# A change to a kernel

A Trainium2 kernel in Tile for eight cores. Each change is traced through the code before it is run; then its result is given, and at the end why.

## The inputs

From the reference program:

~~~python
D_MODEL = 1024
BATCH = 1
SEQ = 256
DEPTH = 1
DEC_BATCH = 1
DEC_SEQ = 2048
PAST_LEN = 256
GRID_W = 64
CONV_DIM = 512
CONV_WIDTH = 31
N_HEADS = 8
QK_NOPE = 64
QK_ROPE = 32
V_DIM = 64
Q_LORA = 256
KV_LORA = 128
N_EXPERTS = 16
EXPERT_FF = 512
EC_FACTOR = 2
ROPE_BASE = 10000.0
Q_BLOCK = 128
EPS = 1e-6
IN_SIZES = (2 * CONV_DIM, Q_LORA, KV_LORA, QK_ROPE, 2 * D_MODEL)
IN_COLS = sum(IN_SIZES)
IN_SPLITS = tuple(int(s) for s in np.cumsum(IN_SIZES)[:-1])
kernel_name = 'hybrid_conformer_mla_ec_moe_diffusion_step'
~~~

The reference program's inputs, by name, type and shape, before any split over the cores:

~~~text
x_prompt: bfloat16 [1, 256, 1024]
x_sample: bfloat16 [1, 2048, 1024]
cache_ckv: bfloat16 [1, 1, 256, 128]
cache_kpe: bfloat16 [1, 1, 256, 32]
c: bfloat16 [1, 1024]
c_ctx: bfloat16 [1024]
w_ada: bfloat16 [1, 1024, 6144]
b_ada: bfloat16 [1, 6144]
norm1: bfloat16 [1, 1024]
w_in: bfloat16 [1, 1024, 3488]
conv_dw: bfloat16 [1, 31, 512]
conv_dw_b: bfloat16 [1, 512]
conv_ln_g: bfloat16 [1, 512]
conv_ln_b: bfloat16 [1, 512]
w_conv_out: bfloat16 [1, 512, 1024]
q_norm: bfloat16 [1, 256]
w_qb: bfloat16 [1, 256, 768]
kv_norm: bfloat16 [1, 128]
w_kvb: bfloat16 [1, 128, 1024]
w_o_mla: bfloat16 [1, 512, 1024]
w_out: bfloat16 [1, 1024, 1024]
norm2: bfloat16 [1, 1024]
w_router: bfloat16 [1, 1024, 16]
w_e_gate: bfloat16 [1, 16, 1024, 512]
w_e_up: bfloat16 [1, 16, 1024, 512]
w_e_down: bfloat16 [1, 16, 512, 1024]
final_norm: bfloat16 [1024]
~~~

## The kernel

This version passes the check below. Parts that the changes do not touch are left out, as marked.

~~~python
import numpy as np
import ml_dtypes
import concourse.bass as bass
from concourse.libnrt import PhysicalAddress
from concourse.replica_groups import get_dma_mask_from_physical, logical_to_physical_core_id
from concourse import mybir
F32 = mybir.dt.float32
F32R = mybir.dt.float32r
F16 = mybir.dt.float16
BF16 = mybir.dt.bfloat16
I32 = mybir.dt.int32
U32 = mybir.dt.uint32
AF = mybir.ActivationFunctionType
OP = mybir.AluOpType
AX = mybir.AxisListType
ALL = ("core_a", "core_b", "hbm")
GROUPS = [list(range(8))]
EPS = 1e-6
def input_shard_spec():
    return {
        "w_ada": (None, None, ALL),
        "b_ada": (None, ALL),
        "w_qb": (None, None, ALL),
        "w_kvb": (None, None, ALL),
        "w_e_gate": (None, ALL, None, None),
        "w_e_up": (None, ALL, None, None),
        "w_e_down": (None, ALL, None, None),
    }
def _tables():
    n, half = 2048, 16
    rows = n // 64
    r = np.repeat(np.arange(rows), 64).astype(np.float32)
    c = np.tile(np.arange(64), rows).astype(np.float32)
    fr = (10000.0 ** (-np.arange(0, half, 2, dtype=np.float32) / half)).astype(np.float32)
    ar, ac = r[:, None] * fr, c[:, None] * fr
    cos = np.concatenate([np.cos(ar), np.cos(ar), np.cos(ac), np.cos(ac)], 1).astype(np.float32)
    sin = np.concatenate([-np.sin(ar), np.sin(ar), -np.sin(ac), np.sin(ac)], 1).astype(np.float32)
    tok = np.concatenate([cos, sin], 1)
    return tok, np.ascontiguousarray(tok.T)
def kernel(tc, ins, outs, dbg=None):
    nc = tc.nc
    P = 128
    tok_np, feat_np = _tables()
    bf = ml_dtypes.bfloat16
    c_tok = nc.inline_tensor(tok_np, name="c_tok")
    c_feat = nc.inline_tensor(feat_np, name="c_feat")
    c_id32 = nc.inline_tensor(np.eye(128, dtype=np.float32), name="c_id32")
    c_id16 = nc.inline_tensor(np.eye(128, dtype=np.float16), name="c_id16")
    c_idbf = nc.inline_tensor(np.eye(128).astype(bf), name="c_idbf")
    msk = np.ones((8, 128, 2), np.float32)
    msk[0, :, 0] = 0.0
    msk[7, :, 1] = 0.0
    c_msk = nc.inline_tensor(msk, name="c_msk")
    tri = np.triu(np.ones((128, 128)), 1).astype(bf)
    ones_ = np.ones((128, 128)).astype(bf)
    blk = np.kron(np.eye(2), np.ones((64, 64))).astype(bf)
    c_tri = nc.inline_tensor(np.concatenate([tri, ones_, blk], 1), name="c_tri")
    sel = np.zeros((128, 2, 128), np.float32)
    sel[0, 0, :] = 1.0
    sel[64, 1, :] = 1.0
    c_sel = nc.inline_tensor(sel.reshape(128, 256), name="c_sel")
    bsel = np.zeros((6, 130), np.float32)
    for a in range(2):
        bsel[3 * a:3 * a + 3, 64 * a:64 * a + 64] = 1.0
        bsel[3 * a:3 * a + 3, 128 + a] = 1.0
    c_bsel = nc.inline_tensor(bsel.astype(bf), name="c_bsel")
    NR = 4
    pst = np.zeros((128, NR), np.int32)
    for i in range(NR):
        pst[:, i] = (np.arange(128) % 64 + 1) << (24 - 6 * i)
    c_pst = nc.inline_tensor(pst, name="c_pst")
    caps = np.tile(np.array([256.0, 32.0], np.float32), (128, 1))
    c_caps = nc.inline_tensor(caps, name="c_caps")
    row = np.zeros((128, 18), np.int64)
    for ch in range(16):
        row[:, ch] = (ch % 2) * 1024 + (ch // 2) * 128 + np.arange(128)
    for ch in range(2):
        row[:, 16 + ch] = ch * 128 + np.arange(128)
    pay = np.stack([row // 64, row % 64], -1).astype(np.float16)
    c_pay = nc.inline_tensor(pay.reshape(128, 36), name="c_pay")
    x_s, x_p = ins["x_sample"], ins["x_prompt"]
    pid = nc.partition_id()
    pid_sp = nc.sync.partition_id()
    left = (pid + 7) % 8
    right = (pid + 1) % 8
    import contextlib
    es = contextlib.ExitStack()
    with es:
        const = es.enter_context(tc.tile_pool(name="const", bufs=1))
        dram = es.enter_context(tc.tile_pool(name="dram", bufs=1, space=bass.MemoryType.DRAM))
        ps = es.enter_context(tc.tile_pool(name="ps", bufs=4, space=bass.MemoryType.PSUM))
        wk = es.enter_context(tc.tile_pool(name="wk", bufs=2))
        arena = es.enter_context(tc.tile_pool(name="arena", bufs=1))
        def A(shape, dt, off, name):
            return arena.tile(shape, dt, name=name, offset=off)
        R2, R3, R4, R5, R6, R7, R8, R9, R10 = 55808, 88064, 103936, 112128, 122304, 135456, 144672, 149792, 157984
        def mmt(shape=None, dt=F32):
            return ps.tile(shape or [P, 512], dt, tag="mm", bufs=4, name="mmt")
        def dump(name, ap, eng=None):
            if dbg is not None and name in dbg:
                (eng or nc.sync).dma_start(dbg[name], ap)
        V, S, G, T = nc.vector, nc.scalar, nc.gpsimd, nc.tensor
        id32 = const.tile([P, P], F32, name="id32")
        id16 = const.tile([P, P], F16, name="id16")
        idbf = const.tile([P, P], BF16, name="idbf")
        vrows = const.tile([64, P], BF16, name="vrows")
        V.memset(vrows[:], 0.0)
        xt = A([P, 3, 1024], BF16, R2, "xt")
        wada = A([P, 8, 768], BF16, R2 + 29568, "wada")
        winA = A([P, 8, 1440], BF16, 0, "winA")
        winG = A([P, 8, 2048], BF16, 23040, "winG")
# ... lines 112 to 114 left out
        nc.sync.dma_start(vrows[8:16, :], ins["c_ctx"][:].rearrange("(k p) -> k p", p=P))
        nc.scalar.dma_start(idbf[:], c_idbf[:, :])
        nc.sync.dma_start(vrows[16:24, :], ins["norm1"][0, :].rearrange("(k p) -> k p", p=P))
        nc.scalar.dma_start(vrows[24:30, :], ins["b_ada"][0, :].rearrange("(k p) -> k p", p=P))
# ... lines 119 to 122 left out
        dwr = const.tile([31, 512], BF16, name="dwr")
        nc.gpsimd.dma_start(dwr[:], ins["conv_dw"][0])
        for k in range(0, 8, 2):
            (nc.sync if k % 4 == 0 else nc.scalar).dma_start(wada[:, k:k + 2, :], wsrc[:, k:k + 2, :])
        nc.sync.dma_start(xt[0:128, 1, :], x_s[0, bass.ds(pid * 256 + 66, 128), :])
        nc.sync.dma_start(xt[62:128, 0, :], x_s[0, bass.ds(pid * 256, 66), :])
        nc.sync.dma_start(xt[0:62, 2, :], x_s[0, bass.ds(pid * 256 + 194, 62), :])
        nc.sync.dma_start(xt[30:62, 0, :], x_p[0, bass.ds(pid * 32, 32), :])
        nc.sync.dma_start(xt[0:15, 0, :], x_p[0, bass.ds(left * 32 + 17, 15), :])
        nc.sync.dma_start(xt[15:30, 0, :], x_p[0, bass.ds(right * 32, 15), :])
# ... lines 133 to 137 left out
        qkg = const.tile([P, 384], BF16, name="qkg")
        nc.sync.dma_start(qkg[:, 0:256], ins["q_norm"][0:1, :].broadcast_to([P, 256]))
        nc.sync.dma_start(qkg[:, 256:384], ins["kv_norm"][0:1, :].broadcast_to([P, 128]))
        rtok = const.tile([P, 3, 64], F32, name="rtok")
        nc.sync.dma_start(rtok[:, 1:3, :], c_tok[bass.ds(pid * 256, 256), :].rearrange("(a p) f -> p a f", p=P))
        V.memset(rtok[:, 0, 0:32], 1.0)
        V.memset(rtok[:, 0, 32:64], 0.0)
        mask = const.tile([P, 2], F32, name="mask")
        nc.sync.dma_start(mask[:], c_msk[bass.ds(pid, 1), :, :].rearrange("o p t -> (o p) t"))
        wkv = const.tile([P, 128], BF16, name="wkv")
        nc.sync.dma_start(wkv[:], ins["w_kvb"][0])
        wqr = const.tile([P, 2, 96], BF16, name="wqr")
        nc.sync.dma_start(wqr[:], ins["w_qb"][0].rearrange("(k p) c -> p k c", p=P))
        cck = const.tile([P, 2, 128], BF16, name="cck")
        nc.sync.dma_start(cck[:], ins["cache_ckv"][0, 0].rearrange("(a p) f -> p a f", p=P))
        ckp = const.tile([P, 2, 32], BF16, name="ckp")
        nc.sync.dma_start(ckp[:], ins["cache_kpe"][0, 0].rearrange("(a p) f -> p a f", p=P))
        for h in range(2):
            nc.sync.dma_start(winA[:, :, 512 - 512 * h:1024 - 512 * h], wisrc[:, :, 512 - 512 * h:1024 - 512 * h])
        rfeat = A([P, 2048], F32, R9, "rfeat")
        nc.sync.dma_start(rfeat[64:128, :], c_feat[:, :])
        wco = A([P, 4, 1024], BF16, R4, "wco")
        for q4 in range(4):
            c0 = 1440 + q4 * 512
# ... lines 162 to 164 left out
        partS = dram.tile([2048, 1024], BF16, name="partS")
        partP = dram.tile([256, 1024], BF16, name="partP")
        zt = const.tile([P, 512], BF16, name="zt")
        V.memset(zt[:], 0.0)
        nc.sync.dma_start(partS[:].rearrange("(p a) (b d) -> p (a b) d", p=P, b=2), zt[:].unsqueeze(1).to_broadcast([P, 32, 512]))
        nc.sync.dma_start(partP[:].rearrange("(p a) (b d) -> p (a b) d", p=P, b=2), zt[:].unsqueeze(1).to_broadcast([P, 4, 512]))
        onesh = const.tile([P, P], F16, name="onesh")
        V.memset(onesh[:], 1.0 / 512)
        onesb = const.tile([P, P], BF16, name="onesb")
        V.memset(onesb[:], 1.0 / 512)
        epst = const.tile([P, 1], F32, name="epst")
        V.memset(epst[:], EPS)
        negh = const.tile([P, 4], F32, name="negh")
        V.memset(negh[:], -0.5)
        pv = mmt([P, 512], BF16)
        T.transpose(pv[:, 0:64], vrows[:], idbf[0:64, 0:64])
        vc = const.tile([P, 64], F32, name="vc")
        V.tensor_copy(vc[:], pv[:, 0:64])
        sg = wk.tile([P, 16], F32, name="sg")
        S.activation(sg[:], vc[:, 0:16], AF.Tanh, scale=0.5)
        sl = wk.tile([P, 16], F32, name="sl")
        V.scalar_tensor_tensor(sl[:], sg[:], 1.0, vc[:, 0:16], OP.add, OP.mult)
        V.tensor_scalar(sl[:], sl[:], 0.5, None, OP.mult)
        st = const.tile([P, 8, 4], F16, name="st")
# ... lines 189 to 195 left out
        mtmp = wk.tile([P, 6, 4], F32, name="mtmp")
        V.tensor_copy(mtmp[:].rearrange("p a b -> p (a b)"), pm[:, 0:24])
        mloc = const.tile([P, 6, 2], F32, name="mloc")
        V.tensor_tensor(mloc[:], mtmp[:, :, 0:2], mtmp[:, :, 2:4], OP.add)
        V.tensor_tensor(mloc[:], mloc[:], vc[:, 24:30].unsqueeze(2).to_broadcast([P, 6, 2]), OP.add)
        mall = const.tile([P, 8, 12], F32, name="mall")
        with tc.collective(replica_groups=GROUPS, shared_outs=[mall[:]], sems=1) as cc:
            (recv,) = cc.sems
            inc = cc.remote_dma_broadcast_einops(mall[:], mloc[:].rearrange("p a b -> p (a b)"), remote_sem=recv, repeat="R p f -> S p R f")
            cc.wait_inc(recv, inc, acquire=[mall[:]])
        ss = const.tile([P, 4], F32, name="ss")
        V.memset(ss[:], 1.0)
        rs = const.tile([P, 4], F32, name="rs")
        xT = A([P, 8, 348], F32, R2 + 18432, "xT")
        xs = [None] * 3
        for t in (1, 0, 2):
            n = 128 if t < 2 else 92
            junk = wk.tile([P, 1024], BF16, name="junk", bufs=1)
            S.activation(junk[0:n, :], xt[0:n, t, :], AF.Square, accum_out=ss[0:n, t:t + 1])
        G.tensor_scalar(rs[:], ss[:], 1.0 / 1024, EPS, OP.mult, OP.add)
        G.tensor_tensor(rs[:], rs[:], negh[:], OP.pow)
        for t in (1, 0, 2):
            n = 128 if t < 2 else 92
            xs[t] = A([P, 1024], F32, R2 + 6144 + t * 4096, f"xs{t}")
            V.tensor_scalar(xs[t][0:n, :], xt[0:n, t, :], rs[0:n, t:t + 1], None, OP.mult)
        for k in range(8):
            px = mmt()
            for t in range(3):
                n = 128 if t < 2 else 92
                T.transpose(px[:, t * 128:t * 128 + n], xs[t][0:n, k * 128:(k + 1) * 128], id32[0:n, 0:n])
            (S.copy if k % 2 else V.tensor_copy)(xT[:, k, :], px[:, 0:348])
        mv = mall[:].rearrange("p r (j w) -> p (r j) w", w=2)
        a1 = const.tile([P, 8, 2], F32, name="a1")
# ... lines 229 to 232 left out
        for k in range(8):
            htmp = wk.tile([P, 288], F32, name="htmp")
            for (a, b, w) in ((0, 62, 1), (62, 348, 0)):
                V.tensor_scalar(hh[:, k, a:b], xT[:, k, a:b], a1[:, k, w:w + 1], sh1[:, k, w:w + 1], OP.mult, OP.add)
            for (a, b, w) in ((30, 62, 1), (62, 318, 0)):
                S.activation(htmp[:, a - 30:b - 30], xT[:, k, a:b], AF.Identity, bias=sh1[:, k, w:w + 1], scale=a1[:, k, w:w + 1])
            G.tensor_tensor(hl[:, k, :], htmp[:], hh[:, k, 30:318], OP.subtract)
        for (a, m) in ((0, 0), (15, 1), (318, 0), (333, 1)):
# ... lines 241 to 243 left out
        TT = ((0, 32), (32, 128), (160, 128))
        kvout = const.tile([32, 160], BF16, name="kvout")
        qs = const.tile([P, 6], F32, name="qs")
        V.memset(qs[:], 1.0)
        qr = const.tile([P, 6], F32, name="qr")
        pqs = [ps.tile([P, 512], F32, tag=tg, bufs=2, name="pq") for tg in ("o", "o", "st")]
        for t, (o, n) in enumerate(TT):
            for k in range(8):
                T.matmul(pqs[t][0:n, 0:416], hh[:, k, 30 + o:30 + o + n], winA[:, k, 1024:1440], start=(k == 0), stop=False)
        qkvs = []
        for t, (o, n) in enumerate(TT):
# ... lines 255 to 259 left out
            junk = wk.tile([P, 1024], BF16, name="junk", bufs=1)
# ... lines 261 to 263 left out
        for t, (o, n) in enumerate(TT):
# ... lines 265 to 273 left out
            ksw = wk.tile([P, 32], F32, name="ksw")
# ... lines 275 to 294 left out
        kvd = dram.tile([32, 8, 160], BF16, name="kvd")
        with tc.collective(replica_groups=GROUPS, shared_outs=[gat[:], kvd[:]], sems=2) as cc:
            s0, s1 = cc.sems
            inc = cc.remote_dma_broadcast_einops(gat[:].rearrange("p r a b -> p r (a b)"), snd[:].rearrange("p a b -> p (a b)"), remote_sem=s0, repeat="R p f -> S p R f")
            inc2 = cc.remote_dma_broadcast_einops(kvd[:], kvout[:], remote_sem=s1, repeat="R p f -> S p R f")
            cc.wait_inc(s0, inc, acquire=[gat[:]])
            cc.wait_inc(s1, inc2, acquire=[kvd[:]])
        pdw = mmt([P, 512], BF16)
        for ch in range(4):
            T.transpose(pdw[:, ch * 32:ch * 32 + 31], dwr[:, ch * 128:(ch + 1) * 128], idbf[0:31, 0:31])
        dwT = const.tile([P, 4, 32], BF16, name="dwT")
        V.tensor_scalar(dwT[:, :, 0:31], pdw[:, 0:128].rearrange("p (a b) -> p a b", a=4)[:, :, 0:31], 0.5, None, OP.mult)
        hgb = const.tile([P, 8], F32, name="hgb")
# ... lines 308 to 316 left out
        for ch in range(4):
# ... lines 318 to 320 left out
            sgb = wk.tile([P, 348], F32, name="sgb", bufs=1)
# ... lines 322 to 327 left out
        def conv_taps():
            for ch in range(4):
                pc = ps.tile([P, 512], F32, tag="o", bufs=2, name="pc")
                for tap in range(31):
                    T.matmul(pc[:, 0:318], diags[ch][:, tap, :], vt[:, ch, tap:tap + 318], start=(tap == 0), stop=(tap == 30))
                    if tap % 4 == 3:
                        yield
                S.activation(cv[:, ch, 0:32], pc[:, 0:32], AF.Identity, bias=vc[:, 30 + ch:31 + ch])
                S.activation(cv[:, ch, 32:288], pc[:, 62:318], AF.Identity, bias=vc[:, 30 + ch:31 + ch])
                V.tensor_copy(cvh[:, ch, :], cv[:, ch, :])
                yield
# ... lines 339 to 362 left out
        mrow = const.tile([P, 2, 48], F32, name="mrow")
        V.tensor_copy(mrow[:], mv.rearrange("p g w -> p w g"))
        t2 = wk.tile([P, 2, 8], F32, name="t2")
# ... lines 366 to 371 left out
        mr = const.tile([96, P], F32, name="mr")
        V.tensor_copy(mr[:], pr[0:96, 0:128])
        mr16 = const.tile([96, P], F16, name="mr16")
        V.tensor_copy(mr16[:], pr[0:96, 0:128])
        mdram = dram.tile([2, 48, P], F32, name="mdram")
        nc.sync.dma_start(mdram[:].rearrange("w g p -> (w g) p"), mr[:])
        mdram16 = dram.tile([2, 48, P], F16, name="mdram16")
        nc.sync.dma_start(mdram16[:].rearrange("w g p -> (w g) p"), mr16[:])
        wq = const.tile([P, 2, 128], BF16, name="wq")
# ... lines 381 to 383 left out
        KA = A([97, 2560], F32R, 0, "KA")
        QA = A([97, 2304], F32R, 10240, "QA")
        ckT = A([P, 256], BF16, 19456, "ckT")
        ckP = A([P, 2, 8, 32], F16, 19968, "ckP")
        VA = A([P, 20, 128], F16, R8, "VA")
# ... lines 389 to 391 left out
        id32r = const.tile([P, P], F32R, name="id32r")
        V.tensor_copy(id32r[:], id32[:])
        one1 = const.tile([P, 1], F32, name="one1")
# ... lines 395 to 406 left out
        def cpr(h, a=0, n=256):
            return ckP[:, h, :, :].rearrange("p a b -> p (a b)")[:, a:a + n]
        QS = QA[:, 0:2048].rearrange("p (b r t) -> p r b t", b=4, r=8)
# ... lines 410 to 425 left out
        def build_q(m):
# ... lines 427 to 434 left out
            if m < 4:
                for r in range(2):
                    (S.copy if r else V.tensor_copy)(QS[0:64, 2 * m + r, :, :], pq[0:64, r * 256:r * 256 + 256].rearrange("p (b t) -> p b t", b=4))
                qm = wk.tile([P, 512], F32, name="qm", bufs=1)
# ... lines 439 to 460 left out
        def gate(j):
            pg = mmt()
            for k in range(8):
                T.matmul(pg[:, 0:288], winG[:, k, j * 128:128 + j * 128], hh[:, k, 30:318], start=(k == 0), stop=(k == 7))
            S.activation((cg if j < 8 else ga)[:, j % 8, :], pg[:, 0:288], AF.Tanh, scale=0.5)
        def wco_unit(j):
            pg = mmt()
            for k in range(4):
                T.matmul(pg[:, 0:288], wco[:, k, j * 128:(j + 1) * 128], cs[:, k, :], start=(k == 0), stop=(k == 3))
            V.scalar_tensor_tensor(cg[:, j, :], cg[:, j, :], 1.0, pg[:, 0:288], OP.add, OP.mult)
# ... lines 471 to 483 left out
        def gates():
            for j in range(16):
                gate(j)
                yield
        def wcos():
            for j in range(8):
                wco_unit(j)
                yield
        def chain(*gens):
            for g in gens:
                yield from g
        def merge(*streams):
            live = [[g, n, 0] for g, n in streams]
            while live:
                st_ = min(live, key=lambda z: z[2] / z[1])
                try:
                    next(st_[0])
                    st_[2] += 1
                except StopIteration:
                    live.remove(st_)
        def view(t_, a, t):
            o, n = TT[t]
            return t_[:, a * o:a * o + a * n].rearrange("p (a f) -> p a f", a=a)
        def pass1(b):
            tiles = range(16, 18) if b == 4 else range(4 * b, 4 * b + 4)
            keysets = [(2304, 256)] if b == 4 else [(i * 512, 512 if i < 4 else 256) for i in range(5)]
            for z in tiles:
                mx = wk.tile([P, 5], F32, name="mx", bufs=3)
# ... lines 512 to 523 left out
        def pass2(b, odst):
            chunks = range(18, 20) if b == 4 else range(18)
            n = 256 if b == 4 else 512
            po = ps.tile([P, 512], F32, tag="o", bufs=2, name="po")
            pend = []
            def pv(last):
                ch, pe, first = pend.pop(0)
                T.matmul(po[:, 0:n], VA[:, ch, :], pe[:, 0:n], start=first, stop=last)
            for i, ch in enumerate(chunks):
                pS = ps.tile([P, 512], F32, tag="st", bufs=2, name="pS")
                T.matmul(pS[:, 0:n], KA[:, ch * 128:(ch + 1) * 128], QA[:, b * 512:b * 512 + n], start=True, stop=True)
                pe = wk.tile([P, 512], F16, name="pe", bufs=4)
# ... lines 536 to 543 left out
        def epilogue(b, n, po, odst):
            nq = n // 128
            srow = wk.tile([65, 512], F32, name="srow", bufs=1)
# ... lines 547 to 551 left out
            rc4 = wk.tile([P, 4], F32, name="rc4")
            V.reciprocal(rc4[:, 0:nq], pr_[:, 0:nq])
            rrep = wk.tile([P, 4, 64], F32R, name="rrep", bufs=1)
# ... lines 555 to 559 left out
            rc = wk.tile([64, 512], F32, name="rc", bufs=1)
# ... lines 561 to 563 left out
        def exchange_o(t):
            src, dst = view(osb, 8, t), view(oal, 8, t)
            with tc.collective(replica_groups=GROUPS, shared_outs=[dst], sems=1) as cc:
                (s0,) = cc.sems
                inc = cc.remote_dma_broadcast_einops(dst, src, remote_sem=s0, rearrange="R p S f -> S p R f")
                cc.wait_inc(s0, inc, acquire=[dst])
        def tail(t):
            o, n = TT[t]
# ... lines 572 to 576 left out
            for g in range(2):
# ... lines 578 to 581 left out
                aog = wk.tile([P, 4, 128], F32, name="aog", bufs=1)
# ... lines 583 to 587 left out
            junk = wk.tile([P, 1024], BF16, name="junk", bufs=1)
            for hf in range(2):
# ... lines 590 to 594 left out
                V.tensor_tensor(x2[0:n, t, c], x2[0:n, t, c], xm[0:n, t, c], OP.add)
                S.activation(junk[0:n, c], x2[0:n, t, c], AF.Square, accum_out=s2[0:n, 2 * t + hf:2 * t + hf + 1])
                yield
            V.tensor_tensor(r2[0:n, t:t + 1], s2[0:n, 2 * t:2 * t + 1], s2[0:n, 2 * t + 1:2 * t + 2], OP.add)
# ... lines 599 to 601 left out
            for g in (0, 1):
                ph = mmt()
                for b in range(4):
                    T.transpose(ph[:, b * 128:b * 128 + n], x2[0:n, t, (g * 4 + b) * 128:(g * 4 + b + 1) * 128], id32[0:n, 0:n])
                p3 = ph[:].rearrange("p (b c) -> p b c", b=4)[:, :, 0:n]
                S.copy(x2T[:, g * 4:g * 4 + 4, 0:n], p3)
                yield
            h2 = A([P, 1024], F32, 47616, f"h2_{t}")
            h2b = wk.tile([P, 1024], BF16, name="h2b", tag="b2k")
            for hf in range(2):
                c = slice(hf * 512, (hf + 1) * 512)
                V.scalar_tensor_tensor(h2[0:n, c], x2[0:n, t, c], r2[0:n, t:t + 1], rowv["A2", w][0:n, c], OP.mult, OP.mult)
                if hf == 0:
                    pl = mmt()
                    for k in range(8):
# ... lines 617 to 619 left out
            lg = wk.tile([P, 16], F32, name="lg")
# ... lines 621 to 623 left out
            nm = wk.tile([P, 2], F32, name="nm")
            V.tensor_reduce(nm[0:n, 0:1], lg[0:n, :], AX.X, OP.max, negate=True)
            ex = wk.tile([P, 16], F32, name="ex")
            S.activation(ex[0:n, :], lg[0:n, :], AF.Exp, bias=nm[0:n, 0:1], accum_out=nm[0:n, 1:2])
            V.reciprocal(nm[0:n, 1:2], nm[0:n, 1:2])
            V.tensor_scalar(ex[0:n, :], ex[0:n, :], nm[0:n, 1:2], None, OP.mult)
            ex3 = wk.tile([P, 16, 3], BF16, name="ex3")
# ... lines 631 to 636 left out
            pt = mmt([P, 1024], BF16)
            T.transpose(pt[0:48, 0:n], ex3[0:n, :, :].rearrange("p a b -> p (a b)"), idbf[0:n, 0:n])
            V.tensor_copy(affT[:, o:o + n], pt[0:48, 0:n])
            yield
        def keep_warm(n):
            pw = mmt()
            for _ in range(n):
                T.matmul(pw[:], id16[:], rowv["g2", 0][:, 0:512], start=True, stop=True)
        def gather_h2(t):
            n = TT[t][1]
            dst = h2dP[:]
            with tc.collective(replica_groups=GROUPS, shared_outs=[dst], sems=1) as cc:
                (s0,) = cc.sems
                inc = cc.remote_dma_broadcast_einops(dst, h2d_in[t][:, :], remote_sem=s0, repeat="R t d -> S (R t) d")
                cc.wait_inc(s0, inc, acquire=[dst])
        def ov(t, b):
            return view(osb, 8, t) if t == 0 else view(osb, 8, t)[:, :, (b % 2) * 64:(b % 2) * 64 + 64]
        def run(g):
            for _ in g:
                pass
        def rest(t):
            yield from tail(t)
            if t == 0:
                gather_h2(t)
            yield
# ... lines 662 to 665 left out
        lp = es.enter_context(tc.tile_pool(name="lp", bufs=1))
        wo = A([P, 4, 1024], BF16, R2, "wo")
        nc.sync.dma_start(wo[:], ins["w_o_mla"][0].rearrange("(k p) c -> p k c", p=P))
        wout = A([P, 8, 1024], BF16, R2 + 8192, "wout")
        nc.sync.dma_start(wout[:], ins["w_out"][0].rearrange("(k p) c -> p k c", p=P))
        xm = A([P, 3, 1024], BF16, R2 + 24576, "xm")
        nc.sync.dma_start(xm[0:32, 0, :], x_p[0, bass.ds(pid * 32, 32), :])
        nc.sync.dma_start(xm[:, 1:3, :], x_s[0, bass.ds(pid * 256, 256), :].rearrange("(a p) f -> p a f", p=P))
        wr = lp.tile([P, 8, 16], BF16, name="wr")
        nc.sync.dma_start(wr[:], ins["w_router"][0].rearrange("(k p) c -> p k c", p=P))
        wr32 = lp.tile([P, 8, 16], F32, name="wr32")
        G.tensor_copy(wr32[:], wr[:])
        wrA = lp.tile([P, 2, 8, 16], F32, name="wrA")
# ... lines 679 to 683 left out
        crow = lp.tile([1, 160], F32, name="crow")
        V.memset(crow[:, 32:160], 1.0)
        V.tensor_copy(crow[:, 0:32], pcs[0:1, 0:32])
        pcs2 = mmt()
        T.matmul(pcs2[:, 0:32], crow[:, 32:160], crow[:, 0:32], start=True, stop=True)
        cstT = lp.tile([P, 32], F32, name="cstT")
        V.tensor_copy(cstT[:], pcs2[:, 0:32])
        rowv = {}
        for (nm, g0, dt, off) in (("g1", 16, F16, R3 + 8192), ("A2", 32, F32, R9), ("B2", 24, F32, R3), ("g2", 40, F16, R9 + 8192)):
            for w in range(2):
                sz = 4096 if dt == F32 else 2048
                rt_ = A([P, 1024], dt, off + w * sz, f"{nm}{w}")
                rowv[nm, w] = rt_
                src = (mdram if dt == F32 else mdram16)[w:w + 1, g0:g0 + 8, :].rearrange("w g p -> w (g p)")
                nc.sync.dma_start(rt_[:], src.broadcast_to([P, 1024]))
        triT = lp.tile([P, 384], BF16, name="triT")
        nc.sync.dma_start(triT[:], c_tri[:, :])
        selT = lp.tile([P, 256], F32, name="selT")
        nc.sync.dma_start(selT[:], c_sel[:, :])
        bselT = lp.tile([6, 130], BF16, name="bselT")
        nc.sync.dma_start(bselT[:], c_bsel[:, :])
        pstT = lp.tile([P, NR], I32, name="pstT")
        nc.sync.dma_start(pstT[:], c_pst[:, :])
        capT = lp.tile([P, 2], F32, name="capT")
        nc.sync.dma_start(capT[:], c_caps[:, :])
        payT = lp.tile([P, 18, 2, 4], F16, name="payT")
        payS = lp.tile([P, 18, 2], F16, name="payS")
# ... lines 711 to 713 left out
        iot = lp.tile([P, 256], F16, name="iot")
        G.iota(iot[:], [[1, 256]], base=0, channel_multiplier=0, allow_small_or_imprecise_dtypes=True)
        Z = A([P, 18, 97], F16, R3 + 12288, "Z")
        G.memset(Z[:], 0.0)
        p1s = chain(pass1(4), pass1(0), pass1(1), pass1(2), pass1(3))
        def take(g, n):
            for _ in range(n):
                try:
                    next(g)
                except StopIteration:
                    return
                yield
        merge((chain(conv_norm(), gates(), wcos()), 29), (take(p1s, 36), 36))
        we = []
        def load_w(e, which):
            off = ((23040, 31232, 39424), (47616, 0, 8192))[e][which]
            nm = ("w_e_gate", "w_e_up", "w_e_down")[which]
            t_ = A([P, 8, 512] if which < 2 else [P, 4, 1024], BF16, off, f"we{e}{which}")
            if e == 1:
                G.tensor_copy(t_[0:6, 0, 0:1], af[:, 0, 0:1])
            nc.sync.dma_start(t_[:], ins[nm][0, e].rearrange("(k p) c -> p k c", p=P))
            return t_
        we.append([load_w(0, i) for i in range(3)])
        fnb = A([P, 1024], BF16, R4 + 28672, "fnb")
        nc.sync.dma_start(fnb[:], ins["final_norm"][:].unsqueeze(0).broadcast_to([P, 1024]))
        osb = A([64, 8 * 288], F16, R4 + 12288, "osb")
        oal = A([64, 8 * 288], F16, R4 + 16896, "oal")
        oap = A([P, 4 * 288], F16, R4 + 21504, "oap")
        mix = A([P, 8, 288], F16, R4 + 23808, "mix")
        x2 = A([P, 3, 1024], F32, R4, "x2")
        s2 = lp.tile([P, 6], F32, name="s2")
        V.memset(s2[:], 1.0)
        r2 = lp.tile([P, 4], F32, name="r2")
        h2d_in = [dram.tile([n, 1024], BF16, name=f"h2d_in{t}") for t, (o, n) in enumerate(TT)]
        h2dS = dram.tile([2048, 1024], BF16, name="h2dS")
        h2dP = dram.tile([256, 1024], BF16, name="h2dP")
        affT = lp.tile([48, 288], BF16, name="affT")
        epi = []
        def flush():
            yield
            while epi:
                yield from epi.pop(0)
        def ex_o(t):
            yield from flush()
            exchange_o(t)
            yield
# ... lines 760 to 763 left out
        merge((pass2(3, ov(2, 3)), 19), (chain(flush(), rest(1)), 22))
        run(ex_o(2))
        run(tail(2))
        nc.sync.dma_start(outs[2][0, 0].rearrange("(r t) f -> t r f", r=8), kvd[:, :, 0:128])
        nc.sync.dma_start(outs[3][0, 0].rearrange("(r t) f -> t r f", r=8), kvd[:, :, 128:160])
        dump("x2", x2[:])
        af = A([6, 8, 288], BF16, R7 + 4608, "af")
        with tc.collective(replica_groups=GROUPS, shared_outs=[af[:], h2dS[0:1024, :], h2dS[1024:2048, :]], sems=3) as cc:
            i0 = cc.remote_dma_broadcast_einops(af[:], affT[:], remote_sem=cc.sems[0], rearrange="R (S a) f -> S a R f")
            cc.wait_inc(cc.sems[0], i0, acquire=[af[:]])
            for t in (1, 2):
                dst = h2dS[(t - 1) * 1024:t * 1024, :]
                i1 = cc.remote_dma_broadcast_einops(dst, h2d_in[t][:, :], remote_sem=cc.sems[t], repeat="R t d -> S (R t) d")
                cc.wait_inc(cc.sems[t], i1, acquire=[dst])
        ye = [None] * 3
        ye[0] = A([P, 2, 1024], BF16, 16384, "ye0")
        we.append([load_w(1, i) for i in range(3)])
        afb = A([P, 8, 288], F32, R2, "afb")
        afh = A([P, 8, 288], BF16, R7, "afh")
        x2r = [[A([P, 512], F32R, ((20480, R3 + 12800)[hf] if t == 0 else R4 + 18432 + (t - 1) * 4096 + hf * 2048), f"x2r{t}{hf}") for hf in range(2)] for t in range(3)]
        for r in range(8):
            pb = mmt()
            T.matmul(pb[:, 0:288], bselT[:, 0:128], af[:, r, :], start=True, stop=True)
            V.tensor_copy(afh[:, r, :], pb[:, 0:288].bitcast(BF16).rearrange("p (f two) -> p f two", two=2)[:, :, 1])
            S.copy(afb[:, r, :], pb[:, 0:288])
        for t in range(3):
            n = TT[t][1]
            for hf in range(2):
                S.copy(x2r[t][hf][0:n, :], x2[0:n, t, hf * 512:(hf + 1) * 512])
        pk = mmt()
        afp = lp.tile([6, 256], BF16, name="afp")
        G.tensor_copy(afp[:].rearrange("p (r t) -> p r t", r=8), af[:, :, 0:32])
        for ch in range(18):
            if ch < 16:
                src = af[:, ch // 2, 32 + (ch % 2) * 128:160 + (ch % 2) * 128]
            else:
                src = afp[:, (ch - 16) * 128:(ch - 15) * 128]
            T.matmul(pk[:, ch * 2:ch * 2 + 2], src, bselT[:, 128:130], start=True, stop=True)
        afk = lp.tile([P, 18, 2], F32, name="afk")
        V.tensor_copy(afk[:].rearrange("p a b -> p (a b)"), pk[:, 0:36])
        lo = lp.tile([P, 2], I32, name="lo")
        V.memset(lo[:], 0)
        cj = A([P, 8, 256], BF16, R2 + 25600, "cj")
        cjp = wk.tile([P, 8, 32], BF16, name="cjp", bufs=1)
        for i in range(NR):
            th = wk.tile([P, 2], I32, name="th")
            V.tensor_tensor(th[:], lo[:], pstT[:, i:i + 1].to_broadcast([P, 2]), OP.add)
            thf = th[:].bitcast(F32)
            cnt = wk.tile([P, 2], F32, name="cnt")
            src = afh if i < 2 else afb
            G.tensor_scalar(cjp[:], src[:, :, 0:32], thf[:, 1:2], None, OP.is_ge)
            V.tensor_scalar(cj[:], src[:, :, 32:288], thf[:, 0:1], None, OP.is_ge, OP.add, accum_out=cnt[:, 0:1])
            V.tensor_reduce(cnt[:, 1:2], cjp[:].rearrange("p a b -> p (a b)"), AX.X, OP.add)
            se = wk.tile([P, 2], BF16, name="se")
            V.tensor_tensor(se[:], cnt[:], capT[:], OP.is_ge)
            pn = mmt()
            T.matmul(pn[:, 0:2], triT[:, 256:384], se[:], start=True, stop=True)
            dl = wk.tile([P, 2], I32, name="dl")
            V.tensor_scalar(dl[:], pn[:, 0:2], float(1 << (24 - 6 * i)), None, OP.mult)
            V.tensor_tensor(lo[:], lo[:], dl[:], OP.add)
        pth = mmt()
        for e in range(2):
            T.matmul(pth[:, e * 2:e * 2 + 2], selT[:, e * 128:(e + 1) * 128], lo[:].bitcast(F32), start=True, stop=True)
        thr = lp.tile([P, 2, 2], F32, name="thr")
        V.tensor_copy(thr[:].rearrange("p a b -> p (a b)"), pth[:, 0:4])
        mk = lp.tile([P, 18, 2], BF16, name="mk")
        V.tensor_tensor(mk[:, 0:16, :], afk[:, 0:16, :], thr[:, :, 0].unsqueeze(1).to_broadcast([P, 16, 2]), OP.is_ge)
        V.tensor_tensor(mk[:, 16:18, :], afk[:, 16:18, :], thr[:, :, 1].unsqueeze(1).to_broadcast([P, 2, 2]), OP.is_ge)
        exc = lp.tile([P, 18, 2], BF16, name="exc")
        V.memset(exc[:], 0.0)
        ca = wk.tile([P, 16, 2], F32, name="ca")
        V.tensor_copy(ca[:], mk[:, 0:16, :])
        for sft in (1, 2, 4, 8):
            cb = wk.tile([P, 16, 2], F32, name="cb")
# ... lines 838 to 842 left out
        pp = mmt()
        T.matmul(pp[:, 0:36], triT[:, 0:128], mk[:].rearrange("p a b -> p (a b)"), start=True, stop=False)
        T.matmul(pp[:, 0:36], triT[:, 128:256], exc[:].rearrange("p a b -> p (a b)"), start=False, stop=True)
        pos = lp.tile([P, 18, 2], F32, name="pos")
        pf = pos[:].rearrange("p a b -> p (a b)")
# ... lines 848 to 852 left out
        ix = lp.tile([P, 6, 4], F32, name="ix")
        V.memset(ix[:], 0.0)
        idx = lp.tile([P, 6], I32, name="idx")
        val = lp.tile([P, 6], F32, name="val")
        for e in range(2):
            pidx = mmt()
            oh = A([P, 16, 256], F16, R2 + 9216 + e * 8192, f"oh{e}")
            ohp = lp.tile([P, 2, 32], F16, name="ohp", tag=f"ohp{e}")
            for ch in range(16):
                V.tensor_scalar(oh[:, ch, :], iot[:], pos[:, ch, e:e + 1], None, OP.is_equal)
            for ch in range(2):
                V.tensor_scalar(ohp[:, ch, :], iot[:, 0:32], pos[:, 16 + ch, e:e + 1], None, OP.is_equal)
            for hf in range(2):
                for ch in range(16):
                    T.matmul(pidx[:, hf * 4:hf * 4 + 4], oh[:, ch, hf * 128:(hf + 1) * 128], payT[:, ch, e, :], start=(ch == 0), stop=(ch == 15))
            for ch in range(2):
                T.matmul(pidx[0:32, 8:12], ohp[:, ch, :], payT[:, 16 + ch, e, :], start=(ch == 0), stop=(ch == 1))
            V.tensor_copy(ix[:, 3 * e:3 * e + 2, :].rearrange("p a b -> p (a b)"), pidx[:, 0:8])
            V.tensor_copy(ix[0:32, 3 * e + 2, :], pidx[0:32, 8:12])
            c = slice(3 * e, 3 * e + 3)
            V.scalar_tensor_tensor(idx[:, c], ix[:, c, 0], 64.0, ix[:, c, 1], OP.mult, OP.add)
            V.tensor_tensor(val[:, c], ix[:, c, 2], ix[:, c, 3], OP.add)
        keep_warm(0)
        for e in range(2):
# ... lines 877 to 879 left out
            for (g, n, c0) in groups:
                xg = A([P, 1024], BF16, R4 + 12288 + (g % 3) * 2048, f"xg{g}")
                nc.gpsimd.indirect_dma_start(out=xg[0:n, :], out_offset=None, in_=(h2dP if n == 32 else h2dS)[:], in_offset=bass.IndirectOffsetOnAxis(ap=idx[0:n, g:g + 1].bitcast(U32), axis=0))
                for hb in range(2):
                    px = mmt([P, 1024], BF16)
                    for b in range(4):
                        T.transpose(px[:, b * 128:b * 128 + n], xg[0:n, (hb * 4 + b) * 128:(hb * 4 + b + 1) * 128], idbf[0:n, 0:n])
                    p3 = px[:, 0:512].rearrange("p (b c) -> p b c", b=4)[:, :, 0:n]
                    (V.tensor_copy if hb else S.copy)(xgT[:, hb * 4:hb * 4 + 4, c0:c0 + n], p3)
            ac = A([P, 4, 288], BF16, R8 + e * 2304, f"ac{e}")
            for j in range(4):
# ... lines 891 to 896 left out
                sl_ = wk.tile([P, 288], F32, name="sl_")
                S.activation(sl_[:], pg[:, 0:288], AF.Silu)
                V.tensor_tensor(ac[:, j, :], sl_[:], pu[:, 0:288], OP.mult)
                if j == 0:
                    ye[1 + e] = A([P, 8, 1024], BF16, (R2, 23040)[e], f"ye{1 + e}")
            for (g, n, c0) in groups:
                ysb = A([P, 1024], BF16, R3 + 512 + g * 2048, f"ysb{g}")
                for hf in range(2):
                    py = mmt()
                    for k in range(4):
                        T.matmul(py[0:n, :], ac[:, k, c0:c0 + n], wd_[:, k, hf * 512:(hf + 1) * 512], start=(k == 0), stop=(k == 3))
                    c = slice(hf * 512, (hf + 1) * 512)
                    V.scalar_tensor_tensor(ysb[0:n, c], py[0:n, :], val[0:n, g:g + 1], rowv["g2", 1 if n == 32 else 0][0:n, c], OP.mult, OP.mult)
                nc.gpsimd.indirect_dma_start(out=(partP if n == 32 else partS)[:], out_offset=bass.IndirectOffsetOnAxis(ap=idx[0:n, g:g + 1].bitcast(U32), axis=0), in_=ysb[0:n, :], in_offset=None, compute_op=(OP.add if e == 1 else OP.bypass))
        sqd = lp.tile([1, 1], F32, name="sqd")
        S.activation(sqd[:], ac[0:1, 3, 0:1], AF.Square)
        S.activation(sqd[:], sqd[:], AF.Sqrt, bias=epst[0:1, 0:1])
        keep_warm(40)
        s3 = lp.tile([P, 6], F32, name="s3")
        ORD = (1, 2, 0)
        recv = [A([P, 8, 1024], BF16, (39424, R2 + 16384, 0)[t], f"recv{t}") for t in range(3)]
        nn = [TT[t][1] for t in range(3)]
        shared = [recv[t][0:nn[t]] for t in ORD] + [ye[t][:] for t in ORD]
        with tc.collective(replica_groups=GROUPS, shared_outs=shared, sems=8) as cc:
            inc = {}
            piece = {(1, 0): 3, (1, 1): 4, (2, 0): 5, (2, 1): 6, (0, 0): 7}
            for (t, hf), sm in piece.items():
                src = partP[:] if t == 0 else partS[(t - 1) * 1024:t * 1024, hf * 512:(hf + 1) * 512]
                dst = recv[t][0:32] if t == 0 else recv[t][:, :, hf * 512:(hf + 1) * 512]
                inc[t, hf] = cc.remote_dma_broadcast_einops(dst, src, remote_sem=cc.sems[sm], rearrange="R (S t) d -> S t R d")
            for t in ORD:
                o, n = TT[t]
                tm = A([P, 1024], F32, (R3, R9, R9 + 4096)[t], f"tm{t}")
                yo = ye[t][:, 0, :]
                junk = wk.tile([P, 1024], BF16, name="junk", bufs=1)
                for hf in range(2):
                    c = slice(hf * 512, (hf + 1) * 512)
                    if (t, hf) in piece:
                        cc.wait_inc(cc.sems[piece[t, hf]], inc[t, hf], acquire=[recv[t][0:n] if t == 0 else recv[t][:, :, c]])
                    pc = mmt()
                    T.matmul(pc[0:n, :], id32r[0:n, 0:n], x2r[t][hf][0:n, :], start=True, stop=False)
                    for r in range(8):
                        T.matmul(pc[0:n, :], idbf[0:n, 0:n], recv[t][0:n, r, c], start=False, stop=(r == 7))
                    S.activation(junk[0:n, c], pc[0:n, :], AF.Square, accum_out=s3[0:n, 2 * t + hf:2 * t + hf + 1])
                    V.tensor_tensor(tm[0:n, c], pc[0:n, :], fnb[0:n, c], OP.mult)
                rr = wk.tile([P, 1], F32, name="rr")
                V.tensor_tensor(rr[0:n, :], s3[0:n, 2 * t:2 * t + 1], s3[0:n, 2 * t + 1:2 * t + 2], OP.add)
                S.activation(rr[0:n, :], rr[0:n, :], AF.Sqrt, scale=1.0 / 1024, bias=epst[0:n, 0:1])
                V.reciprocal(rr[0:n, :], rr[0:n, :])
                S.activation(yo[0:n, 0:512], tm[0:n, 0:512], AF.Copy, scale=rr[0:n, 0:1])
                V.tensor_scalar(yo[0:n, 512:1024], tm[0:n, 512:1024], rr[0:n, 0:1], None, OP.mult)
                for arm in tc.SwitchCoreId([mybir.EngineType.Pool], n=128):
                    me = arm.logical % 8
                    root = arm.logical - me
                    root_phys = logical_to_physical_core_id(root, arm.node_id_4)
                    if me:
                        pa = PhysicalAddress.from_phys(root_phys, node_id=arm.node_id_4)
                        yd = ye[0][32 * (me % 4):32 * (me % 4) + 32, me // 4, :] if t == 0 else ye[t][:, me, :]
                        cc.remote_dma(yd, yo[0:n, :], remote_sem=cc.sems[t], pid=pa.pnc, routing_id=pa.rid, dma_engine_mask=get_dma_mask_from_physical(int(arm) % 128, root_phys))
                    else:
                        total = sum(bin(get_dma_mask_from_physical(logical_to_physical_core_id(root + r, arm.node_id_4), root_phys)).count("1") for r in range(1, 8))
                        cc.wait_inc(cc.sems[t], total, acquire=[ye[t][:]])
            with tc.If(pid_sp == 0):
                for t in ORD:
                    if t == 0:
                        nc.sync.dma_start(outs[0][0].rearrange("(a p) d -> p a d", a=2), ye[0][:])
                    else:
                        dst = outs[1][0].rearrange("(r t) d -> t r d", r=8)[(t - 1) * 128:t * 128]
                        nc.sync.dma_start(dst[:, 0:4], ye[t][:, 0:4])
                        nc.sync.dma_start(dst[:, 4:8], ye[t][:, 4:8])
~~~

## The check

Each version is built for the chip and then run in the instruction-level simulator with its race detector on. The run must end, and the outputs must be finite and agree with the reference within bounds. A version can fail by a data race, a semaphore race, a deadlock, NaN or inf, wrong values, a read of memory that it has not written, or a refusal by the build. The simulator fills memory that was never written with NaN and refuses most reads of bytes that still belong to an earlier tile. Tile gives a tile its slot at its first write; tiles of one tag take their slots in the order in which the code first writes them, while other ready work may be reordered; a deadlock over slots is found when the kernel is built. The race detector takes semaphore waits and drains, with what follows from them, as order. Queue order serves between TensorE's matmuls and transposes, except in the row-tile case below; on another engine it does not order a compute instruction's write after an earlier compute instruction's read, whatever the distance. It also counts as data races, when nothing orders them, two engines on one PSUM bank and 32-partition quadrant, reads included; two matmuls from different row tiles of one tiling mode into one bank and quadrant; and two Pool instructions in which different Q7 cores both read or both write the same 16 partitions, the cores being counted from each operand's start partition. A wait on an engine's compute instruction covers its earlier compute instructions. Most reads of SBUF or PSUM bytes last written under another tensor's name are refused, padding included.

## Change 1, to the kernel above

~~~diff
--- before.py
+++ after.py
@@ -63,6 +63,7 @@
     for a in range(2):
         bsel[3 * a:3 * a + 3, 64 * a:64 * a + 64] = 1.0
         bsel[3 * a:3 * a + 3, 128 + a] = 1.0
+    c_rep4 = nc.inline_tensor(np.kron(np.ones((4, 4)), np.eye(32)).astype(np.float32), name="c_rep4")
     c_bsel = nc.inline_tensor(bsel.astype(bf), name="c_bsel")
     NR = 4
     pst = np.zeros((128, NR), np.int32)
@@ -776,17 +777,27 @@
                 i1 = cc.remote_dma_broadcast_einops(dst, h2d_in[t][:, :], remote_sem=cc.sems[t], repeat="R t d -> S (R t) d")
                 cc.wait_inc(cc.sems[t], i1, acquire=[dst])
         ye = [None] * 3
-        ye[0] = A([P, 2, 1024], BF16, 16384, "ye0")
+        ye[0] = A([P, 8, 256], BF16, 16384, "ye0")
+        x2c0 = A([P, 256], F32, 20480, "x2c0")
+        fnb0 = A([P, 256], BF16, 22528, "fnb0")
+        for c4 in range(4):
+            cs4, cp4 = slice(c4 * 256, (c4 + 1) * 256), slice(c4 * 32, (c4 + 1) * 32)
+            nc.sync.dma_start(x2c0[cp4, :], x2[0:32, 0, cs4])
+            nc.sync.dma_start(fnb0[cp4, :], fnb[0:32, cs4])
+        rep4 = A([P, P], F32, R3 + 12800, "rep4")
+        nc.sync.dma_start(rep4[:], c_rep4[:, :])
         we.append([load_w(1, i) for i in range(3)])
         afb = A([P, 8, 288], F32, R2, "afb")
         afh = A([P, 8, 288], BF16, R7, "afh")
-        x2r = [[A([P, 512], F32R, ((20480, R3 + 12800)[hf] if t == 0 else R4 + 18432 + (t - 1) * 4096 + hf * 2048), f"x2r{t}{hf}") for hf in range(2)] for t in range(3)]
+        x2r = [None] + [[A([P, 512], F32R, R4 + 18432 + (t - 1) * 4096 + hf * 2048, f"x2r{t}{hf}") for hf in range(2)] for t in (1, 2)]
+        x2r0 = A([P, 256], F32R, 21504, "x2r0")
+        S.copy(x2r0[:], x2c0[:])
         for r in range(8):
             pb = mmt()
             T.matmul(pb[:, 0:288], bselT[:, 0:128], af[:, r, :], start=True, stop=True)
             V.tensor_copy(afh[:, r, :], pb[:, 0:288].bitcast(BF16).rearrange("p (f two) -> p f two", two=2)[:, :, 1])
             S.copy(afb[:, r, :], pb[:, 0:288])
-        for t in range(3):
+        for t in (1, 2):
             n = TT[t][1]
             for hf in range(2):
                 S.copy(x2r[t][hf][0:n, :], x2[0:n, t, hf * 512:(hf + 1) * 512])
@@ -913,54 +924,69 @@
         S.activation(sqd[:], sqd[:], AF.Sqrt, bias=epst[0:1, 0:1])
         keep_warm(40)
         s3 = lp.tile([P, 6], F32, name="s3")
-        ORD = (1, 2, 0)
-        recv = [A([P, 8, 1024], BF16, (39424, R2 + 16384, 0)[t], f"recv{t}") for t in range(3)]
-        nn = [TT[t][1] for t in range(3)]
-        shared = [recv[t][0:nn[t]] for t in ORD] + [ye[t][:] for t in ORD]
+        recv = [A([P, 8, 1024] if t else [P, 8, 256], BF16, (39424, R2 + 16384, 0)[t], f"recv{t}") for t in range(3)]
+        shared = [recv[t][:] for t in range(3)] + [ye[t][:] for t in range(3)]
         with tc.collective(replica_groups=GROUPS, shared_outs=shared, sems=8) as cc:
             inc = {}
-            piece = {(1, 0): 3, (1, 1): 4, (2, 0): 5, (2, 1): 6, (0, 0): 7}
+            piece = {(0, 0): 0, (1, 0): 1, (1, 1): 2, (2, 0): 3}
             for (t, hf), sm in piece.items():
-                src = partP[:] if t == 0 else partS[(t - 1) * 1024:t * 1024, hf * 512:(hf + 1) * 512]
-                dst = recv[t][0:32] if t == 0 else recv[t][:, :, hf * 512:(hf + 1) * 512]
-                inc[t, hf] = cc.remote_dma_broadcast_einops(dst, src, remote_sem=cc.sems[sm], rearrange="R (S t) d -> S t R d")
-            for t in ORD:
-                o, n = TT[t]
-                tm = A([P, 1024], F32, (R3, R9, R9 + 4096)[t], f"tm{t}")
+                if t == 0:
+                    inc[t, hf] = cc.remote_dma_broadcast_einops(recv[0][:], partP[:], remote_sem=cc.sems[sm], rearrange="R (S t) (c d) -> S (c t) R d", sizes={"c": 4})
+                else:
+                    cl = slice(hf * 512, (hf + 1) * 512) if t == 1 else slice(0, 1024)
+                    inc[t, hf] = cc.remote_dma_broadcast_einops(recv[t][:, :, cl], partS[(t - 1) * 1024:t * 1024, cl], remote_sem=cc.sems[sm], rearrange="R (S t) d -> S t R d")
+            sem_near, sem_far = {0: 4, 1: 4, 2: 6}, {0: 4, 1: 5, 2: 7}
+            for t in range(3):
+                W = 512 if t else 256
+                tm = A([P, 1024] if t else [P, 256], F32, (R3, R9, R9 + 4096)[t], f"tm{t}")
                 yo = ye[t][:, 0, :]
                 junk = wk.tile([P, 1024], BF16, name="junk", bufs=1)
-                for hf in range(2):
-                    c = slice(hf * 512, (hf + 1) * 512)
+                for hf in range(2 if t else 1):
+                    c = slice(hf * W, (hf + 1) * W)
                     if (t, hf) in piece:
-                        cc.wait_inc(cc.sems[piece[t, hf]], inc[t, hf], acquire=[recv[t][0:n] if t == 0 else recv[t][:, :, c]])
+                        cc.wait_inc(cc.sems[piece[t, hf]], inc[t, hf], acquire=[recv[t][:, :, c] if t == 1 else recv[t][:]])
                     pc = mmt()
-                    T.matmul(pc[0:n, :], id32r[0:n, 0:n], x2r[t][hf][0:n, :], start=True, stop=False)
+                    T.matmul(pc[:, 0:W], id32r[:], x2r[t][hf][:] if t else x2r0[:], start=True, stop=False)
                     for r in range(8):
-                        T.matmul(pc[0:n, :], idbf[0:n, 0:n], recv[t][0:n, r, c], start=False, stop=(r == 7))
-                    S.activation(junk[0:n, c], pc[0:n, :], AF.Square, accum_out=s3[0:n, 2 * t + hf:2 * t + hf + 1])
-                    V.tensor_tensor(tm[0:n, c], pc[0:n, :], fnb[0:n, c], OP.mult)
+                        T.matmul(pc[:, 0:W], idbf[:], recv[t][:, r, c], start=False, stop=(r == 7))
+                    S.activation(junk[:, c], pc[:, 0:W], AF.Square, accum_out=s3[:, 2 * t + hf:2 * t + hf + 1])
+                    V.tensor_tensor(tm[:, c], pc[:, 0:W], fnb[:, c] if t else fnb0[:], OP.mult)
                 rr = wk.tile([P, 1], F32, name="rr")
-                V.tensor_tensor(rr[0:n, :], s3[0:n, 2 * t:2 * t + 1], s3[0:n, 2 * t + 1:2 * t + 2], OP.add)
-                S.activation(rr[0:n, :], rr[0:n, :], AF.Sqrt, scale=1.0 / 1024, bias=epst[0:n, 0:1])
-                V.reciprocal(rr[0:n, :], rr[0:n, :])
-                S.activation(yo[0:n, 0:512], tm[0:n, 0:512], AF.Copy, scale=rr[0:n, 0:1])
-                V.tensor_scalar(yo[0:n, 512:1024], tm[0:n, 512:1024], rr[0:n, 0:1], None, OP.mult)
+                if t:
+                    V.tensor_tensor(rr[:], s3[:, 2 * t:2 * t + 1], s3[:, 2 * t + 1:2 * t + 2], OP.add)
+                    ssq = rr
+                else:
+                    ssq = mmt()
+                    T.matmul(ssq[:, 0:1], rep4[:], s3[:, 0:1], start=True, stop=True)
+                S.activation(rr[:], ssq[:, 0:1], AF.Sqrt, scale=1.0 / 1024, bias=epst[:])
+                V.reciprocal(rr[:], rr[:])
+                if t:
+                    S.activation(yo[:, 0:512], tm[:, 0:512], AF.Copy, scale=rr[:, 0:1])
+                    V.tensor_scalar(yo[:, 512:1024], tm[:, 512:1024], rr[:, 0:1], None, OP.mult)
+                else:
+                    V.tensor_scalar(yo, tm[:], rr[:, 0:1], None, OP.mult)
                 for arm in tc.SwitchCoreId([mybir.EngineType.Pool], n=128):
                     me = arm.logical % 8
                     root = arm.logical - me
                     root_phys = logical_to_physical_core_id(root, arm.node_id_4)
                     if me:
                         pa = PhysicalAddress.from_phys(root_phys, node_id=arm.node_id_4)
-                        yd = ye[0][32 * (me % 4):32 * (me % 4) + 32, me // 4, :] if t == 0 else ye[t][:, me, :]
-                        cc.remote_dma(yd, yo[0:n, :], remote_sem=cc.sems[t], pid=pa.pnc, routing_id=pa.rid, dma_engine_mask=get_dma_mask_from_physical(int(arm) % 128, root_phys))
+                        sm = cc.sems[(sem_near if me < 4 else sem_far)[t]]
+                        cc.remote_dma(ye[t][:, me, :], yo, remote_sem=sm, pid=pa.pnc, routing_id=pa.rid, dma_engine_mask=get_dma_mask_from_physical(int(arm) % 128, root_phys))
                     else:
-                        total = sum(bin(get_dma_mask_from_physical(logical_to_physical_core_id(root + r, arm.node_id_4), root_phys)).count("1") for r in range(1, 8))
-                        cc.wait_inc(cc.sems[t], total, acquire=[ye[t][:]])
+                        near, far = (sum(bin(get_dma_mask_from_physical(logical_to_physical_core_id(root + r, arm.node_id_4), root_phys)).count("1") for r in rs_) for rs_ in (range(1, 4), range(4, 8)))
+                        if t == 1:
+                            cc.wait_inc(cc.sems[4], near + near + far, acquire=[ye[0][:], ye[1][:, 0:4]])
+                            cc.wait_inc(cc.sems[5], far, acquire=[ye[1][:, 4:8]])
+                        elif t == 2:
+                            cc.wait_inc(cc.sems[6], near, acquire=[ye[2][:, 0:4]])
+                            cc.wait_inc(cc.sems[7], far, acquire=[ye[2][:, 4:8]])
             with tc.If(pid_sp == 0):
-                for t in ORD:
-                    if t == 0:
-                        nc.sync.dma_start(outs[0][0].rearrange("(a p) d -> p a d", a=2), ye[0][:])
-                    else:
-                        dst = outs[1][0].rearrange("(r t) d -> t r d", r=8)[(t - 1) * 128:t * 128]
-                        nc.sync.dma_start(dst[:, 0:4], ye[t][:, 0:4])
-                        nc.sync.dma_start(dst[:, 4:8], ye[t][:, 4:8])
+                dst = outs[1][0].rearrange("(r t) d -> t r d", r=8)
+                o0 = outs[0][0].rearrange("(r t) (c d) -> c t r d", r=8, c=4)
+                nc.sync.dma_start(dst[0:128, 0:4], ye[1][:, 0:4])
+                for c4 in range(4):
+                    nc.sync.dma_start(o0[c4], ye[0][c4 * 32:(c4 + 1) * 32])
+                nc.sync.dma_start(dst[0:128, 4:8], ye[1][:, 4:8])
+                nc.sync.dma_start(dst[128:256, 0:4], ye[2][:, 0:4])
+                nc.sync.dma_start(dst[128:256, 4:8], ye[2][:, 4:8])
~~~

### Trace

1. The hunks, in order.
 - Constants: new `c_rep4`, [128,128] F32 in DRAM.
 - Before expert 1's weights: `ye[0]` becomes [P,8,256] at 16384. `x2c0` is at 20480, `x2r0` at 21504, `fnb0` at 22528 and `rep4` at R3+12800. Eight copies on the SP queue fold the prompt's 32 rows into 128 partitions. `x2r` keeps only t = 1, 2.
 - Receive: `recv[0]` shrinks to [P,8,256]. The pieces take semaphores 0 to 3, and (2,0) covers the full width.
 - Loop: the order goes from `ORD = (1, 2, 0)` to 0, 1, 2. `tm` for t=0 is [P,256] at R3. The prompt's sum of squares goes through a matmul with `rep4` into an "mm" slot.
 - Return: semaphores 4 to 7, split into near and far. The root waits only at t = 1 and 2.
 - Output: `o0` is stored in four parts.

2. Is `c_rep4` the right matrix? `np.kron(np.ones((4, 4)), np.eye(32))` has a 1 where p % 32 equals q % 32. `T.matmul(ssq[:, 0:1], rep4[:], s3[:, 0:1], ...)` therefore sums partitions t, 32+t, 64+t and 96+t, and gives every one of them the total. Row c·32+t holds token t, columns 256c to 256c+255, so this is the full 1024-column sum. `s3[:, 0:1]` is written on all 128 partitions by the `accum_out` first. Both operands are F32 in SBUF and the output is PSUM, so this closes.

3. Do the low-offset tiles collide? `ye[0]` is 8·256·2 = 4096 bytes, 16384 to 20480. `x2c0` is 1024 bytes, to 21504; `x2r0` 1024, to 22528; `fnb0` 512, to 23040. Expert 0's gate weight starts at 23040, and expert 1's down weight occupies 8192 to 16384. The ranges touch but do not overlap.

4. Who writes them? For c4 = 0, 1, 3, `cp4` is 0:32, 32:64 and 96:128, and `cs4` is 0:256, 256:512 and 768:1024. All four trips fill 128 partitions of both tiles, before `S.copy(x2r0[:], x2c0[:])` and the later read of `fnb0`. `x2[0:32, 0, ...]` is the 32 prompt rows, and `fnb` is a row broadcast to all partitions. The sources are right.

5. `rep4` takes 512 bytes from 100864 to 101376. The last `ysb` is g = 5: R3+512+5·2048+2048 = R3+12800 = 100864, so it ends where `rep4` begins. `Z` covers R3+12288 to R3+15780, but its tile() call comes earlier, and the old `x2r` tile replaced it at the same bytes. Some intermediate tiles are left out (the allocation of `xgT` among them), so no more is claimed here.

6. Does the exchange map the prompt correctly? `"R (S t) (c d) -> S (c t) R d"` with c=4 sends token t, column block c, to partition c·32+t, source core R in the second dimension. This matches `recv[0]` [128,8,256] and the layout of `x2r0`. Whether the builder takes this grouping is not shown by the printed lines. No fault follows.

7. Return semaphores. Semaphore 4 gets t=0 near, t=0 far and t=1 near: near+far+near. The wait is `near + near + far`, the full sum, so it cannot pass on a subset. Semaphore 5 gets t=1 far, 6 gets t=2 near, 7 gets t=2 far, each awaited in full. The incoming pieces use 0 to 3, disjoint. No wait can be met by the wrong increments.

8. Does the changed loop order disturb shared bytes? The sizes:
 - `recv[1]` starts at R2+16384 = 55808+16384 = 72192 and is 8·1024·2 = 16384 bytes, ending at 88576.
 - `tm` for t=0 starts at R3 = 88064 and is 1024 bytes, ending at 89088.
 The overlap is 88064 to 88576, 512 bytes: `recv[1][:, 7, 768:1024]`. These are live data, core 7's contribution to the second half of tile 1.

9. Was that harmless before? The old order ran t=1 first, so both halves of `recv[1]` had been read by `T.matmul(..., recv[t][0:n, r, c], ...)` before `tm0` was written last. Tile only had to make `tm0` wait for earlier readers. In the new order `tm0`'s first write, `V.tensor_tensor(tm[:, c], pc[:, 0:W], fnb0[:], OP.mult)`, is traced before any read of `recv[1]`.

10. What does Tile do with it? `recv[1]` gets its place at its first write, ahead of the loop. `tm0` needs those bytes free. `recv[1]` is released only after its last accessor, the r=7 matmul of t=1, hf=1. So `tm0` waits for t=1's matmuls.

11. Can t=1's matmuls run ahead? PSUM gives room: four "mm" slots, with pc of t=0 holding one. But these matmuls need `cc.wait_inc(cc.sems[piece[t, hf]], ...)` for (1,0) and (1,1). The same `wait_inc` is called inside `tc.SwitchCoreId([mybir.EngineType.Pool], n=128)`, so these waits appear to sit on Pool. The t=0 switch precedes them there, and its `cc.remote_dma(ye[t][:, me, :], yo, ...)` reads `yo`, produced from `tm0`. The circle is: `tm0` needs `recv[1]` released; that needs t=1's waits; those stand behind the t=0 switch; the switch needs `yo`; `yo` needs `tm0`. As the code stands, only hoisting the waits over a control-flow block would break it, which is not something the printed lines show happening.

12. The remaining overlaps: `recv[0]` is 39424 to 43520, `recv[2]` 0 to 16384, `ye[1]` 55808 to 72192, `ye[2]` 23040 to 39424; `tm1` and `tm2` are at R9 and R9+4096. None of them meets. The stores index `o0[c4]` as [32,8,256] against `ye[0][c4 * 32:(c4 + 1) * 32]`, the same shape. The output side closes.

13. Weighing. Arithmetic, layouts and semaphore totals hold. The one fault is the 512-byte overlap of `tm0` with `recv[1]`, which the reordered loop turns from a reuse after the last read into a reuse before the first. As Tile tracks the slots, the forecast is a cyclic wait found at the build. Should the scheduler lift t=1's waits over the switch, the version could pass, which is less likely.

Verdict before the run: it deadlocks (chance of passing: 14 in 100).

### Result

The version deadlocked.

~~~text
concourse.bass_interp.DeadlockException: Deadlock detected!
Tile tm0_3147 (needed by I-3161, InstTensorTensor from kernel.py::953) is waiting for a slot of tag 'offset=88064 bytes=1024 bufs=1 align_bytes=32' of pool 'arena' (bufs=1); live tiles on the bytes of that tag's free slots: recv1_3139.
Tile mmt_3475 (needed by I-3476, InstMatmult from kernel.py::949) is waiting for a slot of tag 'mm' of pool 'ps' (bufs=4); all of that tag's slots are held by mmt_3150, mmt_3284, mmt_3297, mmt_3463.
If the tiles on a line above must be live at the same time, raise bufs= for their tag or give some of them another tag.
If tiles on the same bytes must be live at the same time, give one of them other bytes, for example with offset= or a larger ring window.
Core 0, ins I-3167, InstTensorScalarPtr from kernel.py::967 deadlocked waiting for instruction I-3161, InstTensorTensor from kernel.py::953 to complete in instruction I-3167
Core 0, ins I-3168, BassTileSwitchBlock from kernel.py::968 deadlocked waiting for instruction I-3167, InstTensorScalarPtr from kernel.py::967 to complete in instruction I-3168
Core 0, ins I-3283, InstRemoteWaitInc from kernel.py::947 deadlocked waiting for instruction I-3175, InstRemoteDMAHostgenTriggerAnt from kernel.py::975 to start in instruction I-3283
Core 0, ins I-3283, InstRemoteWaitInc from kernel.py::947 deadlocked waiting for instruction I-3238, InstRemoteDMAHostgenTriggerAnt from kernel.py::975 to start in instruction I-3283
~~~

## Trying a fix

Steps 8 to 11 found this: `tm0_3147` waits for bytes 88064 to 89088, of which `recv1_3139` holds 88064 to 88576. Piece wait I-3283 stands behind sends I-3175 and I-3238 through trace ordering, not Pool execution. The exhausted "mm" slots follow. Moving `tm0` to R3+512 clears `recv[1]`'s end at 88576.

~~~diff
--- before.py
+++ after.py
@@ -939,5 +939,5 @@
             for t in range(3):
                 W = 512 if t else 256
-                tm = A([P, 1024] if t else [P, 256], F32, (R3, R9, R9 + 4096)[t], f"tm{t}")
+                tm = A([P, 1024] if t else [P, 256], F32, (R3 + 512, R9, R9 + 4096)[t], f"tm{t}")
                 yo = ye[t][:, 0, :]
                 junk = wk.tile([P, 1024], BF16, name="junk", bufs=1)
~~~

`tm0` now covers 88576 to 89600. It starts where `recv[1]` ends and overlaps only dead tiles, among them `ysb0`, whose scatter precedes the exchange; the old `tm0` covered these bytes too. The first product can then run, `yo` follows, and the sends and the "mm" slots are freed. The remaining risk is a fault hidden by the deadlock, in the folded prompt exchange or the shared return semaphore; their printed totals and layouts hold. Chance of passing: 80 in 100.

The patched version passed the check.

The run confirms that `tm0` at R3+512 breaks the circle and that nothing hidden behind it fails the check; the patched version was not run on a chip. The patch cures the fault for the check and keeps all of the change. It gives up no overlap that the printed lines show: the old `tm0` covered bytes of `ysb0` too. That "only dead tiles" share the bytes is recounted for printed tiles alone.

## Why change 1 failed

The deciding rule, in the message, is that a tile gets bytes only when the live tile on them is done. In the passing kernel `ORD = (1, 2, 0)` protected the shared bytes: `recv[1]`'s last reads came before the first write of t=0's `tm`. The change traces t=0 first, and the build holds t=1's piece wait behind t=0's sends, which need that same write.

On a chip. The build stops while the instructions are being ordered, so no program exists and nothing reaches a chip.

The trace in hindsight. Steps 8 to 11 decided it: the 512-byte overlap recounts, and so does the reversal of the order. One edge had a wrong reason. Step 11 said "these waits appear to sit on Pool": by default `wait_inc` executes nothing and holds no engine; later uses of the buffers in `acquire=` wait. The build keeps the edge while it orders instructions, so the circle drawn is otherwise the reported one.

Step 6's doubt about the `(c d)` grouping is settled by the patched version, which keeps it. Step 5 left `xgT` open because its lines are left out; the patched version keeps `rep4` in place, and its run reports nothing.

To carry over. When a loop over tiles at hand-set offsets is reordered, recompute each byte range. For each overlapping tile that is first written earlier in the code, check that its last use can finish without anything that needs the new tile's first write. If that use waits on a collective, check whether its wait is ordered behind sends that need the new tile.
